# A change to a kernel

A Trainium2 kernel in raw Bass. Each change is traced through the code before it is run; then its result is given, and at the end why.

## The inputs

From the reference program:

~~~python
D_MODEL = 1024
BATCH = 1
SEQ = 512
DEPTH = 1
N_MEM = 256
A_HEADS = 8
HEAD_DIM = 64
A_WIDTH = A_HEADS * HEAD_DIM
IDX_HEADS = 4
IDX_DIM = 64
TOPK_MAX = 256
Q_BLOCK = 128
B_GROUPS = 8
B_WIDTH = D_MODEL - A_WIDTH
CONV_B_WIDTH = 31
MIX_WIDTH = A_WIDTH + B_WIDTH
ROPE_THETA = 500000.0
ROT_DIM = HEAD_DIM // 4
CROSS_HEADS = 4
CROSS_HEAD_DIM = D_MODEL // CROSS_HEADS
D_FF = 2816
FFN_CONV_WIDTH = 3
EPS = 1e-6
IN_SPLITS = (A_WIDTH, HEAD_DIM, HEAD_DIM, IDX_HEADS * IDX_DIM, IDX_DIM, IDX_HEADS, 2 * B_WIDTH)
IN_COLS = sum(IN_SPLITS)
CHUNK = 64
MIX_WIDTH_2 = D_MODEL
LRU_WIDTH = MIX_WIDTH_2 // 2
ATT_WIDTH = MIX_WIDTH_2 - LRU_WIDTH
LRU_BLOCKS = 8
LRU_BLOCK_W = LRU_WIDTH // LRU_BLOCKS
CONV_W = 4
LRU_C = 8.0
ATT_HEADS = 8
ATT_HEAD_DIM = ATT_WIDTH // ATT_HEADS
D_FF_2 = -(-8 * D_MODEL // (3 * 256)) * 256
IN_COLS_2 = 2 * LRU_WIDTH + 3 * ATT_WIDTH
_drawn_inputs = setup_inputs
def setup_inputs(seed=0):
    out = dict(first_inputs(seed))
    for name, value in second_inputs(seed + 1).items():
        if name != "x":
            out[name + "_2"] = value
    return out
def setup_inputs(seed=0):
    import zlib
    import numpy as np
    out = dict(_drawn_inputs(seed))
    spreads = {}
    factors = {'norm_mix_g': 2.844,
     'ln_b_g': 3.506,
     'ln_b_b': 3.075,
     'norm_cross_g': 8.0,
     'norm_mem_g': 8.0,
     'norm_ffn_g': 3.397,
     'ffn_conv_b': 4.715,
     'b_rg_2': 50.956,
     'b_ig_2': 27.656}
    for name, (base, spread) in spreads.items():
        noise = np.random.default_rng([zlib.crc32(name.encode()), seed]).standard_normal(out[name].shape)
        drawn = base * np.exp(spread * noise) if base else spread * noise
        out[name] = __import__('jax').numpy.asarray(drawn.astype(out[name].dtype))
    for name, factor in factors.items():
        out[name] = (out[name] * factor).astype(out[name].dtype)
    return out
~~~

## The kernel

This version passes the check below. Parts that the changes do not touch are left out, as marked.

~~~python
import numpy as np
import concourse.bass as bass
from concourse import mybir
from contextlib import ExitStack
F32 = mybir.dt.float32
F32R = mybir.dt.float32r
I32 = mybir.dt.int32
ALU = mybir.AluOpType
ACT = mybir.ActivationFunctionType
P = 128
T = 512
QB = T // P
D = 1024
KB = D // P
F = 2816
FB = F // P
FH = FB // 2
HALF = 64
A_HEADS = 8
IDX_HEADS = 4
TOPK = 128
MB = 256 // P
X_HEADS = 4
X_KB = 256 // P
TAPS = 31
TAPS_FFN = 3
TAPS_LRU = 4
# ... lines 28 to 34 left out
CHUNK, TILE = {}, {}
_c = _t = 0
for _name, _n in GEMMS:
    CHUNK[_name], TILE[_name] = _c, _t
# ... lines 39 to 52 left out
class Steps:
    def __init__(self, eng, sem):
        self.eng, self.sem, self.at = eng, sem, 0
    def step(self, ins):
        ins.then_inc(self.sem, 1)
# ... lines 58 to 69 left out
def build(nc, w8, w11, xT, memT, mem, positions, params, blockdiag, out):
    ctx = ExitStack()
    with ctx:
        def sb(name, shape, dt=F32, where=ctx):
            return where.enter_context(nc.sbuf_tensor(name, shape, dt))
        def sem(name):
            return ctx.enter_context(nc.semaphore(name))
        sb("to_2048", [P, 224])
        weights_raw = sb("weights_raw", [P, 2, FH * P + P])
        weights_high = sb("weights_high", [P, 2, FH * P + P], F32R)
        weights_low = sb("weights_low", [P, 2, FH * P + P], F32R)
# ... lines 81 to 95 left out
        def col(name, n=0, width=1):
            c = PCOL[name]
            return par[:, c + n:c + n + width]
# ... lines 99 to 104 left out
        best = [small[:, c:c + 8] for c in (19, 70, 78)]
# ... lines 106 to 114 left out
        half_pi = small[:, 45:46]
        sp = small[:, 46:62]
        sb("to_2048_again", [P, 208])
        s12 = ExitStack()
# ... lines 119 to 126 stand in the diff
        kiwi = sb("kiwi", [P, T], where=s1)
        kT = sb("kT", [P, 2, T], where=s1)
        kiT = sb("kiT", [P, 2, T], where=s1)
        v_tok = sb("v_tok", [P, QB, HALF], where=s1)
        wi = sb("wi", [P, QB, IDX_HEADS], where=s1)
        cosine = sb("cosine", [P, T], where=s1)
        mem_row = sb("mem_row", [P, MB * P], where=s1)
# ... lines 134 to 140 stand in the diff
        glu = sb("glu", [P, 4, TAPS + 1 + T], where=s1b)
        gate = sb("gate", [P, 4, T], where=s1b)
        conv = sb("conv", [P, 4, T], where=s1b)
        score = sb("score", [P, 3, T], where=s1b)
# ... lines 145 to 150 left out
        s1.close()
# ... lines 152 to 157 left out
        xmasked = sb("xmasked", [P, 2, MB * P], where=s2)
        xprob = sb("xprob", [P, 3, MB * P], where=s2)
# ... lines 160 to 189 left out
        acc = ctx.enter_context(nc.psum_tensor("acc", [P, 2, T], F32))
        aux = [ctx.enter_context(nc.psum_tensor(f"aux{i}", [P, T], F32)) for i in range(6)]
        chunk_landed = [sem("chunk_landed0"), sem("chunk_landed1")]
        weight_high = sem("weight_high")
        weight_low = sem("weight_low")
        chunk_done = sem("chunk_done")
# ... lines 196 to 207 left out
        params_in = sem("params_in")
# ... lines 209 to 211 left out
        memT_in = sem("memT_in")
# ... lines 213 to 215 left out
        x_sums = sem("x_sums")
        row_ready = sem("row_ready")
        wi_done = sem("wi_done")
# ... lines 219 to 226 stand in the diff
        mem_ready = sem("mem_ready")
        glu_clear = sem("glu_clear")
        angle_ready = sem("angle_ready")
# ... lines 230 to 245 left out
        last_conv_steps = sem("last_conv_steps")
# ... lines 247 to 303 left out
        OP = {"x": 0, "a": 8, "out": 12, "oc": 20, "wo": 28, "h": 36,
              "down": 58, "ylru": 66, "yatt": 70, "out2": 74, "h2": 82}
        HALVES = {"out": 0, "oc": 8, "out2": 16}
        SQ = {"out": 0, "wo": 8, "down": 16, "ylru": 32, "yatt": 36, "out2": 40, "down2": 48}
        RT = {"out": 0, "wo": 1, "down": 2, "ylru": 4, "yatt": 5, "out2": 6, "down2": 7}
# ... lines 309 to 317 stand in the diff
        FIRST_PLAN = [("tile", 0, 0, KB), ("tile", 1, 0, KB), ("tile", 2, 0, 4), ("sum",), ("key_turn", 0),
                      ("spread",), ("wi",), ("query_turn", 0), ("key", 0), ("query", 0), ("tile", 2, 4, KB),
                      ("mem_scale", 0, 4), ("tile", 3, 0, 4), ("query_turn", 1), ("query", 1),
                      ("tile", 3, 4, KB), ("mem_scale", 4, 8)]
# ... lines 322 to 333 stand in the diff
                   13: [("glu", 3), ("best",), ("best",), ("query", 2), ("product", 5)],
                   14: [("best",), ("query", 3), ("product", 6), ("product", 7)],
                   15: [("best",), ("best",), ("query", 4), ("product", 8), ("product", 9)]}
        for n in range(5, 16):
            FIRST_PLAN.append(("tile", n, 0, 4))
            if n >= 13:
                FIRST_PLAN.append(("query_turn", n - 11))
            FIRST_PLAN += [("tile", n, 4, KB)] + BETWEEN[n]
        FILLS = [("fill", n, 4 * half, 4 * half + 4) for n in range(2 * KB) for half in range(2)]
        SECOND = [("second", c, t, 2 * k, 2 * k + 2) for c in range(4) for t in range(2) for k in range(2)]
# ... lines 344 to 350 stand in the diff
                FIRST_PLAN.append(("logits", step))
            FIRST_PLAN += FILLS[:fills // 2 + fills % 2]
            if 2 <= step < len(DSA) + 2:
                FIRST_PLAN.append(("prob", step - 2))
            FIRST_PLAN += FILLS[fills // 2 + fills % 2:fills]
            FILLS = FILLS[fills:]
            if step >= 3:
                FIRST_PLAN.append(("value", step - 3))
            if step < CONV_STEPS:
                FIRST_PLAN += [("tap", i) for i in range(step * len(CONV) // CONV_STEPS,
                                                         (step + 1) * len(CONV) // CONV_STEPS)]
            if step < PRODUCT_STEPS:
                rest = len(PRODUCTS) - 10
                FIRST_PLAN += [("product", 10 + i) for i in range(step * rest // PRODUCT_STEPS,
                                                                  (step + 1) * rest // PRODUCT_STEPS)]
            if step >= 10 and step % A_HEADS == 2:
# ... lines 367 to 381 stand in the diff
        BANKS = [item for item in FIRST_PLAN if item[0] in ("prob", "heads")]
        def turn_bank(*item):
            return aux[2 + BANKS.index(item) % 2]
# ... lines 385 to 390 left out
        CROSS_PLAN.append(CROSS_PLAN.pop(-2))
        halves = [("half", c, t, 2 * k, 2 * k + 2) for c in range(4) for t in range(2) for k in range(2)]
        for step in range(12, 20):
# ... lines 394 to 399 left out
        REC_PLAN += [("tile", 0, 0, KB), ("conv", 0), ("tile", 1, 0, KB), ("conv", 1)]
# ... lines 401 to 414 left out
        for k in range(KB):
            AFTER.setdefault(14 + k, []).append(("whole", k))
        for p in range(1, 4):
            parts = [q for n in range(8 + 3 * p, 11 + 3 * p) for q in pieces(n) if q not in ahead]
            for i in range(8):
# ... lines 420 to 423 left out
                if i == 5:
                    REC_PLAN.append(("turn", p))
        halves = [("half", c, t, 2 * k, 2 * k + 2) for c in range(4) for t in range(2) for k in range(2)]
        for step in range(24, 36):
# ... lines 428 to 430 left out
        REC_PLAN += [("att_square", 3), ("last", 0, 0), ("last", 1, 0), ("att_sum",), ("last", 0, 1),
                     ("last", 1, 1), ("att_spread",), ("last", 0, 2), ("last", 1, 2), ("att_row",)]
        SQUARES = [item for item in REC_PLAN if item[0] in ("square", "att_square")]
# ... lines 434 to 439 stand in the diff
            return (DSA[step][0] + 1) * P
# ... lines 441 to 448 stand in the diff
                if k == 2:
                    sp.dma_start(weights_raw[:, 1, 0:KB * P], w8[1]).then_inc(chunk_landed[1], 16)
# ... lines 451 to 461 stand in the diff
                         w11[bass.ds(2 * m + s, 1)].rearrange("a p n -> (a p) n"), FH * P)
            with sp.Fori(CHUNK["in2"] // 2, CHUNK["down2"] // 2) as m:
                for s in range(2):
                    load(m, s, w8_chunk(2 * m + s - 16), KB * P)
            with sp.Fori(0, 8) as m:
                for s in range(2):
                    load(m + CHUNK["down2"] // 2, s,
                         w11[bass.ds(2 * m + s + 16, 1)].rearrange("a p n -> (a p) n"), FH * P)
            for tt in range(QB):
                sp.wait_ge(out_ready, tt + 1)
                sp.dma_start(out[tt * P:(tt + 1) * P, :], y_tok[:, tt]).then_inc(stored, 16)
            sp.wait_ge(stored, 16 * QB)
        @block.gpsimd
        def _(pool):
            made = [0]
            def then(ins):
                made[0] += 1
                ins.then_inc(consts_ready, 1)
# ... lines 480 to 500 left out
            then(g.affine_select(out=both[:, :, 8:16], in_=both[:, :, 8:16], compare_op=ALU.not_equal,
                                 fill=1.0, base=0, pattern=[[0, 2], [-1, 8]], channel_multiplier=1))
            then(g.affine_select(out=causal[:], in_=causal[:], compare_op=ALU.is_ge, fill=NEG, base=0,
# ... lines 504 to 520 stand in the diff
                j = n[0] if n else 0
                if what == "tile" and n[2] == KB:
                    low_after(j)
                elif what == "fill" and n[2] == KB:
# ... lines 525 to 541 stand in the diff
                    pool.wait_ge(tile_out[s], TILE["in"] // 2 + 2 + b + 1)
                    t = gate[:, b] if s else glu[:, b, TAPS - 1:TAPS - 1 + T]
                    g.tensor_tensor(t, t, row_factor[:], ALU.mult).then_inc(glu_scaled, 1)
                elif what == "glu":
                    pool.wait_ge(glu_gate, j + 1)
                    t = glu[:, j, TAPS - 1:TAPS - 1 + T]
                    g.tensor_tensor(t, t, gate[:, j], ALU.mult).then_inc(glu_ready, 1)
                elif what == "product" and PRODUCTS[j][1] > 0:
                    b = PRODUCTS[j][0]
                    pool.wait_ge(products, j + 1)
                    if adds_before(j):
                        pool.wait_ge(last_conv_steps, adds_before(j))
                    g.tensor_tensor(conv[:, b], conv[:, b], product[:, j % 2], ALU.add
                                    ).then_inc(last_conv_steps, 1)
            for first, end, cols in ((CHUNK["out"] + 6, CHUNK["down"], KB * P),
                                     (CHUNK["down"], CHUNK["in2"], FH * P),
                                     (CHUNK["in2"], CHUNK["in2"] + 2, KB * P)):
                lows(first, end, cols)
            pool.wait_ge(chunk_done, CHUNK["in2"])
            for b in range(QB):
                g.memset(v2[:, b], 0.0).then_inc(v2_clear, 1)
                low(CHUNK["in2"] // 2 + 1 + b // 2, b % 2, KB * P)
            for first, end, cols in ((CHUNK["in2"] + 6, CHUNK["down2"], KB * P),
                                     (CHUNK["down2"], CHUNKS, FH * P)):
                lows(first, end, cols)
        NCONST = 17
        @block.scalar
        def _(act):
            a = nc.scalar
# ... lines 571 to 582 stand in the diff
                act.wait_ge(chunk_landed[s], 16)
                a.copy(weights_high[:, s, 0:KB * P], weights_raw[:, s, 0:KB * P]).then_inc(weight_high, 1)
            def square_x(k):
                if k >= 4:
                    act.wait_ge(x_summed, max(k - 4, 1))
                a.activation(gate[:, k % 4], residual[:, k], ACT.Square).then_inc(x_squared, 1)
# ... lines 589 to 591 left out
            act.wait_ge(params_in, 16)
            for k in range(KB):
                act.wait_ge(x_in[k], 16)
                a.activation(a_high[:, k], residual[:, k], ACT.Copy, scale=col("g_mix", k)
# ... lines 596 to 602 left out
            def tile_ends(n):
                if n < 4:
                    dst = (kiwi[:], qiT[:, 0], qiT[:, 1], kv[:])[n]
                elif n < 12:
                    b = n // 2 - 2
                    dst = gate[:, b] if n % 2 else glu[:, b, TAPS - 1:TAPS - 1 + T]
                else:
                    dst = qT[:, n - 12]
# ... lines 611 to 623 stand in the diff
                    for b in range(MB):
                        at_ = (n - KB) // 4 * T
                        a.activation(vc[:, b, at_:at_ + T], acc[:, b], ACT.Copy,
                                     scale=tok_factor[:, QB + b:QB + b + 1]).then_inc(tile_out[b], 1)
            def conv_product(i):
                b, k = PRODUCTS[i]
                src, weight = glu[:, b, k:k + T], col("conv_w", b * TAPS + k)
                act.wait_ge(glu_ready, b + 1)
                if k == 0:
                    act.wait_ge(glu_clear, 1)
                    ins = a.activation(conv[:, b], src, ACT.Identity, scale=weight, bias=col("conv_b", b))
                else:
                    if adds_before(i - 1):
                        act.wait_ge(last_conv_steps, adds_before(i - 1))
                    ins = a.activation(product[:, i % 2], src, ACT.Copy, scale=weight)
                ins.then_inc(products, 1)
            for what, *n in FIRST_PLAN:
# ... lines 641 to 645 left out
                elif what == "second" and n[1] == 1 and n[3] == 4:
                    q = CHUNK["out"] + j
                    high_next(q // 2, q % 2)
                elif what == "sum":
                    act.wait_ge(x_sums, 1)
                    a.activation(tok_root[:, 0:QB], aux[5][:, 0:QB], ACT.Sqrt, scale=1.0 / D, bias=eps
                                 ).then_inc(token_root, 1)
                elif what == "spread":
                    act.wait_ge(angle_ready, 2)
# ... lines 655 to 664 stand in the diff
                        own.step(a.activation(mem_tok[:, b], mem_tok[:, b], ACT.Square,
                                              accum_out=tok_sum[:, b:b + 1]))
                    own.settle()
                    a.activation(tok_root[:, QB:QB + MB], tok_sum[:, 0:MB], ACT.Sqrt, scale=1.0 / D, bias=eps
                                 ).then_inc(mem_root, 1)
                elif what == "index":
                    act.wait_ge(index_logits, j + 1)
                    w = (INDEX[j][0] + 1) * P
                    a.activation(aux[j % 4][:, 0:w], aux[j % 4][:, 0:w], ACT.Relu,
                                 scale=HALF ** -0.5 * IDX_HEADS ** -0.5).then_inc(rel_ready, 1)
                elif what == "gate":
                    act.wait_ge(glu_scaled, 2 * j + 2)
                    a.activation(gate[:, j], gate[:, j], ACT.Sigmoid).then_inc(glu_gate, 1)
                elif what == "product":
                    conv_product(j)
                elif what == "chosen":
                    act.wait_ge(angle_ready, 3)
                    a.activation(sp[:, 0:4], sp[:, 0:4], ACT.Exp, scale=-1.0).then_inc(softplus_exp, 1)
# ... lines 683 to 693 left out
                elif what == "prob":
# ... lines 695 to 698 left out
                    a.copy(probT[:, j % 2, 0:w], turn_bank(what, j)[:, 0:w]).then_inc(probT_ready, 1)
# ... lines 700 to 704 left out
                elif what == "mean":
                    for b in range(4):
                        act.wait_ge(centred, b + 1)
                        a.activation(gate[:, b], conv[:, b], ACT.Square).then_inc(centred_squared, 1)
# ... lines 709 to 712 left out
                elif what == "ln_spread":
                    for b in range(4):
# ... lines 715 to 717 left out
                        a.copy(a_high[:, 4 + b], conv[:, b]).then_inc(b_high_ready, 1)
# ... lines 719 to 722 left out
            def residual_tile(m, s, n, sq, op, gain, dst):
# ... lines 724 to 728 left out
                a.activation(dst[:, bass.ds(n, 1)], residual[:, bass.ds(n, 1)], ACT.Copy,
                             scale=dcol(gain, n)).then_inc(operand_high, 1)
# ... lines 731 to 735 left out
            def cross_step(step):
# ... lines 737 to 753 left out
                if j >= 0 and j % QB == QB - 1:
                    h = CROSS[j][0]
                    for d in range(2):
                        act.wait_ge(x_heads_done, 2 * h + d + 1)
                        a.copy(o_high[:, 2 * h + d], aux[4 + d][:]).then_inc(operand_high, 1)
# ... lines 759 to 772 left out
            def ffn(name, dst, last_cols, rt, base_):
                def pair(m, n, first=False, cols=KB * P):
# ... lines 775 to 784 left out
                    a.copy(dst[:, bass.ds(n, 1)], work[:, bass.ds(1, 1)]).then_inc(operand_high, 1)
# ... lines 786 to 791 left out
            def down_tile(m, t, s, n, next_cols):
# ... lines 793 to 795 left out
                act.wait_ge(summed, SQ["down"] + 2 * n)
                a.activation(square[:], residual[:, bass.ds(n, 1)], ACT.Square).then_inc(squared, 1)
                a.activation(work[:, bass.ds(0, 1)], residual[:, bass.ds(n, 1)], ACT.Square,
                             scale=dcol("g_final", n)).then_inc(squared, 1)
                a.activation(a_high[:, bass.ds(n, 1)], residual[:, bass.ds(n, 1)], ACT.Copy,
                             scale=both_gains[:, bass.ds(n, 1)]).then_inc(operand_high, 1)
            with act.Fori(0, 3) as i:
                for s in range(2):
                    down_tile(CHUNK["down"] // 2 + 2 * i + s, TILE["down"] // 2 + i, s, 2 * i + s, FH * P)
            for s in range(2):
                down_tile(CHUNK["down"] // 2 + 6 + s, TILE["down"] // 2 + 3, s, 6 + s,
                          FH * P if s == 0 else KB * P)
# ... lines 808 to 818 left out
            def squares(src, n, before_, count, sem_):
                act.wait_ge(sem_, count)
                act.wait_ge(summed, before_)
                a.activation(square[:], src[:, n], ACT.Square).then_inc(squared, 1)
            def high_part(src, block, gain):
                a.activation(y_high[:, block], src, ACT.Copy, scale=gain).then_inc(operand_high, 1)
            def stick_step(step):
                if step % 8 == 3 and 3 < step < 35:
                    p = step // 8 - 1
                    act.wait_ge(stick_heads, 8 * (p + 1))
                    a.copy(q2[:, p], aux[4][:]).then_inc(att_out, 1)
                if step < len(STICK):
# ... lines 831 to 835 left out
                    a.activation(take[:, step % 3, 0:w], aux[sub][:, 0:w], ACT.Sigmoid,
                                 scale=HALF ** -0.5).then_inc(breaks, 1)
                    if step >= 2:
                        act.wait_ge(taken, step - 1)
                    a.activation(stay[:, step % 2, 0:w], aux[sub][:, 0:w], ACT.Sigmoid,
                                 scale=-HALF ** -0.5).then_inc(breaks, 1)
                j = step - 2
                if 0 <= j < len(STICK):
# ... lines 844 to 847 left out
                    a.copy(takeT[:, j % 2, 0:w], aux[2 + j % 2][:, 0:w]).then_inc(takenT_ready, 1)
            for what, *n in REC_PLAN:
# ... lines 850 to 857 left out
                elif what == "gate":
# ... lines 859 to 862 left out
                    a.activation(gates[:, r], aux[2 + (2 * j + r) % 4][:], ACT.Sigmoid,
                                 bias=col(("b_rg", "b_ig")[r], j)).then_inc(lgates_ready, 1)
# ... lines 865 to 912 left out
            def last_tile(m, t, s, n, more=True):
# ... lines 914 to 924 left out
                a.activation(work[:, s], residual[:, bass.ds(n, 1)], ACT.Copy,
                             scale=dcol("g_final2", n)).then_inc(out_scaled, 1)
# ... lines 927 to 934 left out
        def _(dve):
# ... lines 936 to 942 left out
            def add_x(j):
# ... lines 944 to 947 left out
                v.tensor_tensor(square_sum[:], other, gate[:, j % 4], ALU.add).then_inc(x_summed, 1)
            dve.wait_ge(params_in, 16)
# ... lines 950 to 975 left out
            def rope(t, plain, table, bank):
# ... lines 977 to 980 left out
                v.tensor_tensor(t, t, bank, ALU.add).then_inc(roped, 1)
                dve.wait_ge(roped, turned[0])
            def key_rope(t, plain, bank):
# ... lines 984 to 988 left out
                own.step(v.tensor_tensor(t[0:HALF, 0], t[0:HALF, 0], bank[0:HALF], ALU.add))
# ... lines 990 to 992 left out
            def add_residual(s, n, t):
                v.tensor_tensor(residual[:, bass.ds(n, 1)].rearrange("p a n -> p (a n)"), acc[:, s],
                                residual[:, bass.ds(n, 1)].rearrange("p a n -> p (a n)"), ALU.add
                                ).then_inc(tile_out[s], 1)
                dve.wait_ge(tile_out[s], t + 1)
            def by_token(x_, width):
                return x_[:, 0:QB].rearrange("p (b f) -> p b f", f=1).broadcast_to([P, QB, width])
            rows = [score[:, qb - 1, 0:(qb + 1) * P] for qb in range(1, QB)]
            def conv_tap(i):
                b, k = CONV[i]
                src, weight = glu[:, b, k:k + T], col("conv_w", b * TAPS + k)
                if i == 0 or CONV[i - 1][0] != b:
                    dve.wait_ge(glu_ready, b + 1)
                if i:
                    dve.wait_ge(conv_steps, i)
# ... lines 1008 to 1019 stand in the diff
                if what == "sum":
                    dve.wait_ge(token_root, 1)
                    v.reciprocal(tok_factor[:, 0:QB], tok_root[:, 0:QB]).then_inc(x_factor, 1)
                elif what == "spread":
# ... lines 1024 to 1046 left out
                elif what == "index":
# ... lines 1048 to 1051 left out
                    dst, src, weight = score[:, qb - 1, 0:w], aux[j % 4][:, 0:w], wi[:, qb, h:h + 1]
                    if j:
                        dve.wait_ge(rel_used, j)
                    if h == 0:
                        v.tensor_scalar(dst, src, weight, None, ALU.mult).then_inc(rel_used, 1)
# ... lines 1057 to 1064 left out
                elif what == "best":
# ... lines 1066 to 1068 left out
                    for i, row in enumerate(rows):
                        own.settle(lag=2)
                        own.step(v.match_replace(out=row, in_to_replace=best[i], in_values=row,
                                                 imm_value=CHOSEN))
                elif what == "chosen":
                    for row in rows:
# ... lines 1075 to 1077 left out
                elif what == "mem_root":
                    dve.wait_ge(mem_root, 1)
                    v.reciprocal(tok_factor[:, QB:QB + MB], tok_root[:, QB:QB + MB]).then_inc(mem_factor, 1)
                elif what == "mem_spread":
                    dve.wait_ge(mem_spread, 1)
                    v.tensor_copy(mem_row[:], aux[5][:, 0:MB * P]).then_inc(mem_ready, 1)
                    dve.wait_ge(mem_ready, 1)
                elif what == "fill" and n[2] == KB and j < KB:
                    dve.wait_ge(chunk_done, CHUNK["kc"] + j + 1)
                    v.tensor_tensor(kcT[:, j], acc[:, j % 2, 0:MB * P], mem_row[:], ALU.mult
                                    ).then_inc(tile_out[j % 2], 1)
                elif what == "logits":
# ... lines 1090 to 1096 stand in the diff
                    mask = causal[:] if qb == 0 else score[:, qb - 1, 0:w]
                    v.tensor_tensor_reduce(out=masked[:, j % 2, 0:w], in0=aux[h % 2][:, 0:w], in1=mask,
                                           scale=-HALF ** -0.5, scalar=3e38, op0=ALU.add, op1=ALU.min,
                                           accum_out=least[:, j % 2:j % 2 + 1]
# ... lines 1101 to 1120 left out
                elif what == "mean":
                    dve.wait_ge(mean_ready, 1)
                    for b in range(4):
                        v.scalar_tensor_tensor(conv[:, b], aux[5][:], -1.0 / (4 * P), conv[:, b], ALU.mult,
                                               ALU.add).then_inc(centred, 1)
# ... lines 1126 to 1128 left out
                elif what == "ln_spread":
                    dve.wait_ge(centred, 4)
                    dve.wait_ge(ln_spread, 1)
                    for b in range(4):
                        v.tensor_tensor(conv[:, b], conv[:, b], aux[5][:], ALU.mult).then_inc(ln_scaled, 1)
                elif what == "ln_low":
                    for b in range(4):
                        dve.wait_ge(b_high_ready, b + 1)
                        v.tensor_tensor(a_low[:, 4 + b], conv[:, b], a_high[:, 4 + b].bitcast(F32),
                                        ALU.subtract).then_inc(b_low_ready, 1)
                elif what == "second" and n[3] == 4:
                    if n[1]:
                        dve.wait_ge(chunk_done, CHUNK["out"] + j + 1)
# ... lines 1142 to 1151 left out
            def residual_tile(c, t, s, n):
                dve.wait_ge(chunk_done, c)
# ... lines 1154 to 1156 left out
            def add_squares(count, total_, squares, to=None):
                dve.wait_ge(squared, count)
                v.tensor_tensor(total_ if to is None else to, total_, squares, ALU.add).then_inc(summed, 1)
            def low_part(dst, src_high, n, gain, count):
                dve.wait_ge(operand_high, count)
                v.scalar_tensor_tensor(at(dst, n), at(residual, n), gain, at(src_high, n).bitcast(F32),
                                       ALU.mult, ALU.subtract).then_inc(operand_low, 1)
            def second_half(name, to, gain, dst_high, dst_low):
                own.then(v.memset(aux[5][:], 0.0))
                for n in range(KB):
                    if n % 2:
                        dve.wait_ge(chunk_done, CHUNK[name] + 4 + n // 2 + 1)
# ... lines 1169 to 1177 left out
            def cross_step(step):
# ... lines 1179 to 1193 left out
                if j >= 0 and j % QB == QB - 1:
                    for d in range(2):
                        n = 2 * CROSS[j][0] + d
                        dve.wait_ge(operand_high, OP["oc"] + n + 1)
                        v.tensor_tensor(o_low[:, n], aux[4 + d][:], o_high[:, n].bitcast(F32),
                                        ALU.subtract).then_inc(operand_low, 1)
            for what, n, *span in CROSS_PLAN:
                if what == "query" and span[1] == KB:
                    dve.wait_ge(chunk_done, CHUNK["qc"] + n + 1)
                    v.tensor_tensor(qcT[:, n], acc[:, n % 2], row_factor[:], ALU.mult
                                    ).then_inc(tile_out[n % 2], 1)
                elif what == "half" and span[2] == 4:
                    if span[0]:
                        dve.wait_ge(chunk_done, CHUNK["oc"] + n + 1)
# ... lines 1208 to 1213 left out
            def ffn(name, dst_high, dst_low, op, base, taps):
                def pair(i):
                    t = TILE[name] // 2 + i
                    dve.wait_ge(chunk_done, CHUNK[name] + 2 * i + 1)
                    dst = gated[:, TAPS_FFN - 1:TAPS_FFN - 1 + T] if taps else work[:, 0]
                    ins = v.tensor_tensor(dst, acc[:, 0], row_factor[:], ALU.mult)
                    ins.then_inc(tile_out[0], 1)
                    if taps:
# ... lines 1222 to 1227 left out
                        v.scalar_tensor_tensor(work[:, 0], gated[:, 0:T], dcol("fconv_w", c), work[:, 0],
                                               ALU.mult, ALU.add).then_inc(gate_ready, 1)
                    dve.wait_ge(chunk_done, CHUNK[name] + 2 * i + 2)
                    v.tensor_tensor(work[:, 1], acc[:, 1], row_factor[:], ALU.mult).then_inc(tile_out[1], 1)
# ... lines 1232 to 1258 left out
            def down(i):
                for s in range(2):
                    n = 2 * i + s
                    residual_tile(CHUNK["down"] + 2 * n + 2, TILE["down"] // 2 + i, s, n)
# ... lines 1263 to 1265 left out
                    dve.wait_ge(summed, SQ["down"] + 2 * n + 2)
            own.run(0, KB // 2, 0, down)
            dve.wait_ge(root_ready, RT["down"] + 1)
            v.reciprocal(first_factor, tok_root[:, 0:QB]).then_inc(factor_ready, 1)
            dve.wait_ge(factor_ready, RT["down"] + 1)
            dve.wait_ge(sums_ready, RT["down"] + 2)
            own.then(v.tensor_tensor(scaled_sum, aux[1][:, 0:QB], first_factor, ALU.mult))
            v.tensor_tensor(scaled_sum, scaled_sum, first_factor, ALU.mult).then_inc(rescaled, 1)
            dve.wait_ge(root_ready, RT["down"] + 2)
# ... lines 1275 to 1277 left out
            dve.wait_ge(factor_spread, RT["down"] + 2)
# ... lines 1279 to 1282 left out
            def out_of(n, dst):
                dve.wait_ge(chunk_done, CHUNK["in2"] + n + 1)
                v.tensor_tensor(dst, acc[:, n % 2], row_factor[:], ALU.mult).then_inc(tile_out[n % 2], 1)
                dve.wait_ge(tile_out[n % 2], TILE["in2"] // 2 + n // 2 + 1)
            dve.wait_ge(blockdiag_in, 16)
            def low_of(src, block, gain, count):
                dve.wait_ge(operand_high, count)
                v.scalar_tensor_tensor(y_low[:, block], src, gain, y_high[:, block].bitcast(F32), ALU.mult,
                                       ALU.subtract).then_inc(operand_low, 1)
# ... lines 1292 to 1307 left out
            for what, *n in REC_PLAN:
                j = n[0] if n else 0
                body = lru_in[:, j % 4, TAPS_LRU - 1:TAPS_LRU - 1 + T]
                if what == "conv":
                    for k in range(TAPS_LRU - 1, -1, -1):
                        src, weight = lru_in[:, j, k:k + T], col("lconv_w", j * TAPS_LRU + k)
# ... lines 1314 to 1322 left out
                elif what == "tile" and n[2] == KB:
                    p, kind = (j - 8) // 3, (j - 8) % 3
                    if j < 8:
                        dst = lru_in[:, j, TAPS_LRU - 1:TAPS_LRU - 1 + T] if j < 4 else lru_gate[:, j - 4]
                    else:
                        dst = (vT2[:], q2[:, p], k2[:, p])[kind]
# ... lines 1329 to 1331 left out
                elif what == "half" and n[3] == 4:
                    if n[1]:
                        dve.wait_ge(chunk_done, CHUNK["out2"] + j + 1)
# ... lines 1335 to 1337 left out
                elif what == "before":
                    dve.wait_ge(tanh_ready, j + 1)
                    v.tensor_scalar(inverse_sum[:, j], body, 1.0, None, ALU.add).then_inc(tanh_used, 1)
# ... lines 1341 to 1395 left out
            for n in range(KB):
                if n % 2:
                    dve.wait_ge(chunk_done, CHUNK["out2"] + 4 + n // 2 + 1)
# ... lines 1399 to 1402 left out
                v.tensor_tensor(aux[5][:] if n < KB - 1 else square_sum[:], aux[5][:], square[:], ALU.add
# ... lines 1404 to 1418 left out
                                ).then_inc(out_ready, 1)
        @block.tensor
        def _(pe):
# ... lines 1422 to 1428 stand in the diff
            def chunk(m, s, blocks, bank, operand, k0=0, start=True, stop=True, ready=None, cols=T,
                      first=0, opens=0, closes=None):
                pe.wait_ge(weight_low, 2 * m + s + 1)
                high, low = operand
                closes = (FH if blocks == FH else KB) - 1 if closes is None else closes
                for k in range(first, blocks):
                    if ready is not None:
                        pe.wait_ge(operand_low, ready + k + 1)
                    wide = slice(k * P, (k + 1) * P)
                    passes = ((weights_high, high), (weights_high, low), (weights_low, high))
                    for n, (w, x_) in enumerate(passes):
                        last = t_.matmul(acc[:, bank, 0:cols], w[:, s, wide], x_[:, k0 + k, 0:cols],
                                         start=start and k == opens and n == 0,
                                         stop=stop and k == closes and n == 2)
                if blocks == closes + 1:
                    last.then_inc(chunk_done, 1)
            def free(bank, t):
                pe.wait_ge(tile_out[bank], t)
            def gemm_pair(name, i, operand, cols=T):
# ... lines 1448 to 1465 left out
            def sum_features(count, src, bank):
                pe.wait_ge(summed, count)
# ... lines 1468 to 1484 left out
            def first_tiles():
                order = [(0, 0), (1, 0), (0, 1), (1, 1)] + [(k, s) for k in range(2, KB) for s in range(2)]
                for k, s in order:
                    pe.wait_ge(weight_high, s + 1)
# ... lines 1489 to 1491 left out
                for k in range(KB):
                    pe.wait_ge(operand_low, OP["x"] + k + 1)
                    for s in range(2):
                        t_.matmul(acc[:, s], weights_high[:, s, k * P:(k + 1) * P], a_low[:, k], start=False,
                                  stop=False)
                for s in range(2):
                    pe.wait_ge(weight_low, s + 1)
                    for k in range(KB):
                        last = t_.matmul(acc[:, s], weights_low[:, s, k * P:(k + 1) * P], a_high[:, k],
                                         start=False, stop=k == KB - 1)
                    last.then_inc(chunk_done, 1)
            def in_tile(n, k, end):
# ... lines 1504 to 1506 left out
                chunk(m, s, end, s, A, first=k)
            def blocks_of(src, bank):
                for b in range(QB):
                    last = t_.transpose(bank[:, b * P:(b + 1) * P], src[:, b * P:(b + 1) * P], ident[:])
                return last
# ... lines 1512 to 1536 stand in the diff
                at = BANKS.index(item)
                if at >= 2:
                    kind, j = BANKS[at - 2]
                    if kind == "heads":
# ... lines 1541 to 1543 left out
            def half_tile(name, kind, c, t, k0, end, operand, block0, sem_, before_):
# ... lines 1545 to 1547 left out
                pe.wait_ge(weight_low, q + 1)
                high, low = operand
                for k in range(k0, end):
                    pe.wait_ge(sem_, before_(k))
                    wide = slice((4 * t + k) * P, (4 * t + k + 1) * P)
                    for n, (w, x_) in enumerate(((weights_high, high), (weights_high, low),
                                                 (weights_low, high))):
                        last = t_.matmul(acc[:, t], w[:, q % 2, wide], x_[:, block0 + k],
                                         start=k == 0 and n == 0, stop=k == 3 and n == 2)
                if end == 4:
                    last.then_inc(chunk_done if t else half_done, 1)
            for what, *n in FIRST_PLAN:
# ... lines 1560 to 1574 left out
                elif what == "key_turn":
# ... lines 1576 to 1578 left out
                    src = (kiwi, kv)[j][0:HALF]
# ... lines 1580 to 1647 left out
                elif what == "mean":
                    pe.wait_ge(conv_steps, len(CONV))
                    pe.wait_ge(last_conv_steps, adds_before(len(PRODUCTS)))
# ... lines 1651 to 1728 left out
            def down(name, n, t, s, ready=None, between=None):
# ... lines 1730 to 1746 left out
            def two_factors():
                pe.wait_ge(factor_ready, RT["down"] + 2)
# ... lines 1749 to 1760 left out
            def stick_step(step):
                if step < len(STICK):
# ... lines 1763 to 1769 left out
                    w, rows = (qb + 1) * P, slice(sub * HALF, (sub + 1) * HALF)
# ... lines 1771 to 1865 left out
def _column_blocks(w, starts, width=P):
    rows = w.shape[0] // P
# ... lines 1868 to 1875 left out
def kernel(**a):
# ... lines 1877 to 1894 left out
    for gate, up in ((a["w_gate"][0], a["w_up"][0]), (ffn_in2[:, :F], ffn_in2[:, F:])):
# ... lines 1896 to 1924 left out
    memT = a["mem"][0].T.reshape(KB, P, MB * P).transpose(1, 0, 2)
# ... lines 1926 to 1938 left out
~~~

## The check

Each version is built for the chip and then run in the instruction-level simulator with its race detector on. The run must end, and the outputs must be finite and agree with the reference within bounds. A version can fail by a data race, a semaphore race, a deadlock, NaN or inf, wrong values, a read of memory that it has not written, or a refusal by the build. The simulator fills memory that was never written with NaN and refuses most reads of bytes that still belong to an earlier tile.

## Change 1, to the kernel above

~~~diff
--- before.py
+++ after.py
@@ -119,8 +119,7 @@
         kcT = sb("kcT", [P, KB, MB * P], where=s12)
         vc = sb("vc", [P, MB, D], where=s12)
         s1 = ExitStack()
-        m_high = sb("m_high", [P, KB, MB * P], F32R, s1)
-        m_low = sb("m_low", [P, KB, MB * P], F32R, s1)
+        m_raw = sb("m_raw", [P, KB, MB * P], where=s1)
         qT = sb("qT", [P, 4, T], where=s1)
         qiT = sb("qiT", [P, 2, T], where=s1)
         kv = sb("kv", [P, T], where=s1)
@@ -134,7 +133,6 @@
         sine = sb("sine", [P, T], where=s1)
         s1a = ExitStack()
         sb("not_early", [P, 4 * (TAPS + 1 + T) + 8 * T + 3 * T + 2 * T], where=s1a)
-        mem_raw = sb("mem_raw", [P, KB, MB * P], where=s1a)
         mem_tok = sb("mem_tok", [P, MB, D], where=s1a)
         s1a.close()
         s1b = ExitStack()
@@ -219,8 +217,6 @@
         wi_out = sem("wi_out")
         v_done = sem("v_done")
         mem_scaled = sem("mem_scaled")
-        mem_high = sem("mem_high")
-        mem_low = sem("mem_low")
         mem_root = sem("mem_root")
         mem_factor = sem("mem_factor")
         mem_spread = sem("mem_spread")
@@ -309,9 +305,8 @@
         DSA = [(qb, h) for qb in range(QB) for h in range(A_HEADS)]
         CROSS = [(h, qb) for h in range(X_HEADS) for qb in range(QB)]
         STICK = [(p, qb, sub) for p in range(4) for qb in range(QB) for sub in range(2)]
-        SHARED_TAPS = 9
-        PRODUCTS = [(1, k) for k in range(SHARED_TAPS)] + [(0, k) for k in range(TAPS)]
-        CONV = [(n, k) for n in (2, 3) for k in range(TAPS)] + [(1, k) for k in range(SHARED_TAPS, TAPS)]
+        PRODUCTS = [(n, k) for n in range(2) for k in range(TAPS)]
+        CONV = [(n, k) for n in (2, 3) for k in range(TAPS)]
         INDEX = [(qb, 2 * half + i) for half in range(2) for qb in range(1, QB) for i in range(2)]
         def adds_before(i):
             return sum(k > 0 for _, k in PRODUCTS[:i])
@@ -322,12 +317,12 @@
         for n in range(len(INDEX)):
             FIRST_PLAN += [("index", n)] + ([("tile", 4, 2 * (n // 3), 2 * (n // 3) + 2)] if n % 3 == 2 else [])
         FIRST_PLAN += [("causal",), ("glu_scale", 0)]
-        BETWEEN = {5: [("key_turn", 1), ("glu_scale", 1), ("mem_high", 0, 4), ("mem_low", 0, 2), ("best",),
+        BETWEEN = {5: [("key_turn", 1), ("glu_scale", 1), ("best",),
                        ("key", 1), ("v",), ("mem_root",)],
-                   6: [("glu_scale", 2), ("gate", 0), ("mem_high", 4, 8), ("mem_low", 2, 4), ("best",)],
+                   6: [("glu_scale", 2), ("gate", 0), ("best",)],
                    7: [("glu_scale", 3), ("glu", 0), ("best",), ("best",), ("mem_spread",)],
-                   8: [("glu_scale", 4), ("gate", 1), ("mem_low", 4, 6), ("best",)],
-                   9: [("glu_scale", 5), ("glu", 1), ("best",), ("mem_low", 6, 8)],
+                   8: [("glu_scale", 4), ("gate", 1), ("best",)],
+                   9: [("glu_scale", 5), ("glu", 1), ("best",)],
                    10: [("glu_scale", 6), ("gate", 2), ("best",), ("best",), ("product", 0), ("product", 1)],
                    11: [("glu_scale", 7), ("glu", 2), ("best",), ("product", 2)],
                    12: [("gate", 3), ("best",), ("product", 3), ("product", 4)],
@@ -344,7 +339,7 @@
         FIRST_PLAN += FILLS[:1] + [("query_turn", 5), ("best",), ("query", 5), ("chosen",)]
         FILLS = FILLS[1:]
         FILLS_AT = (1, 1, 2, 1, 2, 1, 2, 1, 1, 1, 2, 1, 1, 1, 2, 1, 1, 1, 1, 0, 1, 1, 1, 0, 1, 0, 1, 0, 1, 0, 1, 0)
-        CONV_STEPS, PRODUCT_STEPS = 25, 24
+        CONV_STEPS, PRODUCT_STEPS = 21, 22
         for step in range(len(DSA) + 3):
             fills = FILLS_AT[step] if step < len(DSA) else 0
             if step < len(DSA):
@@ -367,15 +362,15 @@
                 FIRST_PLAN.append(("norm", step // A_HEADS - 1))
             if step >= 11 and step % A_HEADS == 3 and step < len(DSA):
                 FIRST_PLAN += [("heads", step // A_HEADS - 1), ("heads_out", step // A_HEADS - 1)]
-            if step == 25:
+            if step == 23:
                 FIRST_PLAN.append(("mean",))
+            if step == 24:
+                FIRST_PLAN.append(("variance",))
             if step == 26:
-                FIRST_PLAN.append(("variance",))
-            if step == 28:
                 FIRST_PLAN.append(("ln_spread",))
-            if step == 29:
+            if step == 27:
                 FIRST_PLAN.append(("ln_low",))
-            if step >= 31:
+            if step >= 29:
                 FIRST_PLAN += SECOND[:1]
                 SECOND = SECOND[1:]
         FIRST_PLAN += SECOND[:2] + [("heads", 3), ("heads_out", 3)] + SECOND[2:]
@@ -434,6 +429,8 @@
         def squares_before(*item):
             return SQ["ylru"] + SQUARES.index(item)
         SPREAD = 4
+        def splits(q):
+            return 1 + 2 * KB * (q == CHUNK["out"])
         def w8_chunk(c):
             return w8[bass.ds(c, 1)].rearrange("a p n -> (a p) n")
         def w_of(step):
@@ -441,8 +438,8 @@
         block = ctx.enter_context(nc.Block())
         @block.sync
         def _(sp):
-            def load(m, s, src, cols):
-                sp.wait_ge(weight_low, 2 * m + s - 1)
+            def load(m, s, src, cols, used=weight_low):
+                sp.wait_ge(used, 2 * m + s - 1)
                 sp.dma_start(weights_raw[:, s, 0:cols], src).then_inc(chunk_landed[s], 16)
             sp.dma_start(weights_raw[:, 0, 0:KB * P], w8[0]).then_inc(chunk_landed[0], 16)
             for k in range(KB):
@@ -451,11 +448,14 @@
                 sp.dma_start(residual[:, k], xT[:, k]).then_inc(x_in[k], 16)
             for s in range(2):
                 load(1, s, w8[2 + s], KB * P)
-            sp.dma_start(mem_raw[:], memT).then_inc(memT_in, 16)
+            sp.dma_start(m_raw[:], memT).then_inc(memT_in, 16)
             sp.dma_start(mem_tok[:], mem).then_inc(mem_in, 16)
-            with sp.Fori(2, CHUNK["down"] // 2) as m:
-                for s in range(2):
-                    load(m, s, w8_chunk(2 * m + s), KB * P)
+            for first, end, used in ((2, CHUNK["kc"] // 2 + 1, weight_low),
+                                     (CHUNK["kc"] // 2 + 1, CHUNK["out"] // 2 + 1, chunk_done),
+                                     (CHUNK["out"] // 2 + 1, CHUNK["down"] // 2, weight_low)):
+                with sp.Fori(first, end) as m:
+                    for s in range(2):
+                        load(m, s, w8_chunk(2 * m + s), KB * P, used)
             with sp.Fori(0, 8) as m:
                 for s in range(2):
                     load(m + CHUNK["down"] // 2, s,
@@ -504,17 +504,18 @@
                                  pattern=[[-1, P]], channel_multiplier=1))
             then(g.affine_select(out=strict[:], in_=strict[:], compare_op=ALU.is_gt, fill=NEG, base=0,
                                  pattern=[[-1, P]], channel_multiplier=1))
-            def low(m, s, cols):
+            def low(m, s, cols, count=1):
                 pool.wait_ge(weight_high, 2 * m + s + 1)
                 g.tensor_tensor(weights_low[:, s, 0:cols], weights_raw[:, s, 0:cols],
                                 weights_high[:, s, 0:cols].bitcast(F32), ALU.subtract
-                                ).then_inc(weight_low, 1)
+                                ).then_inc(weight_low, count)
             def lows(first, end, cols):
                 with pool.Fori(first // 2, end // 2) as m:
                     for s in range(2):
                         low(m, s, cols)
             def low_after(q):
-                low((q + 2) // 2, q % 2, KB * P)
+                if not CHUNK["kc"] <= q + 2 < CHUNK["out"]:
+                    low((q + 2) // 2, q % 2, KB * P, splits(q + 2))
             low(0, 0, KB * P)
             low(0, 1, KB * P)
             for what, *n in FIRST_PLAN:
@@ -525,17 +526,6 @@
                     low_after(CHUNK["kc"] + j)
                 elif what == "second" and n[1] == 1 and n[3] == 4:
                     low_after(CHUNK["out"] + j)
-                elif what == "mem_scale":
-                    for k in range(*n):
-                        pool.wait_ge(memT_in, 16)
-                        pool.wait_ge(params_in, 16)
-                        g.tensor_scalar(mem_raw[:, k], mem_raw[:, k], col("g_mem", k), None, ALU.mult
-                                        ).then_inc(mem_scaled, 1)
-                elif what == "mem_low":
-                    for k in range(*n):
-                        pool.wait_ge(mem_high, k + 1)
-                        g.tensor_tensor(m_low[:, k], mem_raw[:, k], m_high[:, k].bitcast(F32), ALU.subtract
-                                        ).then_inc(mem_low, 1)
                 elif what == "glu_scale":
                     b, s = j // 2, j % 2
                     pool.wait_ge(row_ready, 1)
@@ -571,12 +561,15 @@
             own = Steps(act, act_steps)
             act.dma_start(par[:, 0:PCOLS], params).then_inc(params_in, 16)
             act.dma_start(sine[:].bitcast(I32), positions.partition_broadcast(P)).then_inc(positions_in, 16)
-            def high(m, s, cols=KB * P):
+            def high(m, s, cols=KB * P, count=1):
                 act.wait_ge(chunk_landed[s], 16 * (m + 1))
                 act.wait_ge(chunk_done, 2 * m + s - 1)
-                a.copy(weights_high[:, s, 0:cols], weights_raw[:, s, 0:cols]).then_inc(weight_high, 1)
+                a.copy(weights_high[:, s, 0:cols], weights_raw[:, s, 0:cols]).then_inc(weight_high, count)
             def high_next(m, s, cols=KB * P):
                 high(m + 1, s, cols)
+            def high_after(q):
+                if not CHUNK["kc"] <= q + 2 < CHUNK["out"]:
+                    high(q // 2 + 1, q % 2, count=splits(q + 2))
             def tile_done(m, s):
                 act.wait_ge(chunk_done, 2 * m + s + 1)
             def first_high(s):
@@ -611,13 +604,13 @@
                 tile_done(n // 2, n % 2)
                 if n < 4:
                     a.copy(dst, acc[:, n % 2]).then_inc(tile_out[n % 2], 1)
-                    high_next(n // 2, n % 2)
+                    high_after(n)
                 else:
-                    high_next(n // 2, n % 2)
+                    high_after(n)
                     a.copy(dst, acc[:, n % 2]).then_inc(tile_out[n % 2], 1)
             def fill_ends(n):
                 q = CHUNK["kc"] + n
-                high_next(q // 2, q % 2)
+                high_after(q)
                 if n >= KB and n % 4 == 3:
                     act.wait_ge(chunk_done, q + 1)
                     act.wait_ge(mem_factor, 1)
@@ -655,10 +648,11 @@
                     own.step(a.activation(sine[:], sine[:], ACT.Sin))
                     a.activation(cosine[:], cosine[:], ACT.Sin, bias=half_pi, scale=-1.0
                                  ).then_inc(tables_ready, 1)
-                elif what == "mem_high":
+                elif what == "mem_scale":
+                    act.wait_ge(memT_in, 16)
                     for k in range(*n):
-                        act.wait_ge(mem_scaled, k + 1)
-                        a.copy(m_high[:, k], mem_raw[:, k]).then_inc(mem_high, 1)
+                        a.activation(m_raw[:, k], m_raw[:, k], ACT.Copy, scale=col("g_mem", k)
+                                     ).then_inc(mem_scaled, 1)
                 elif what == "mem_root":
                     act.wait_ge(mem_in, 16)
                     for b in range(MB):
@@ -1008,12 +1002,8 @@
                 if k == 0:
                     ins = v.tensor_scalar(aux[5][:], src, weight, col("conv_b", b), ALU.mult, ALU.add)
                 else:
-                    sofar = aux[5][:]
-                    if b == 1 and k == SHARED_TAPS:
-                        dve.wait_ge(last_conv_steps, adds_before(SHARED_TAPS))
-                        sofar = conv[:, b]
                     dst = conv[:, b] if k == TAPS - 1 else aux[5][:]
-                    ins = v.scalar_tensor_tensor(dst, src, weight, sofar, ALU.mult, ALU.add)
+                    ins = v.scalar_tensor_tensor(dst, src, weight, aux[5][:], ALU.mult, ALU.add)
                 ins.then_inc(conv_steps, 1)
             for what, *n in FIRST_PLAN:
                 j = n[0] if n else 0
@@ -1090,7 +1080,7 @@
                     qb, h = DSA[j]
                     w = (qb + 1) * P
                     if j == 0:
-                        dve.wait_ge(mem_low, KB)
+                        dve.wait_ge(mem_root, 1)
                     dve.wait_ge(logits, j + 1)
                     if j >= 2:
                         dve.wait_ge(prob_raw, j - 1)
@@ -1422,7 +1412,6 @@
             t_ = nc.tensor
             A = (a_high, a_low)
             B = (b_high, b_low)
-            M = (m_high, m_low)
             O = (o_high, o_low)
             Y = (y_high, y_low)
             H = (h_high, h_low)
@@ -1512,25 +1501,26 @@
             def memory(n, k, end):
                 q = CHUNK["kc"] + n
                 if n == 0 and k == 0:
-                    pe.wait_ge(mem_low, KB)
+                    pe.wait_ge(mem_scaled, KB)
+                pe.wait_ge(chunk_landed[q % 2], 16 * (q // 2 + 1))
                 if n < KB:
                     if k == 0:
                         free(n % 2, TILE["kc"] // 2 + n // 2)
-                    chunk(q // 2, q % 2, end, q % 2, M, cols=MB * P, first=k)
+                    for i in range(k, end):
+                        last = t_.matmul(acc[:, n % 2, 0:MB * P], weights_raw[:, q % 2, i * P:(i + 1) * P],
+                                         m_raw[:, i], start=i == 0, stop=i == KB - 1)
+                    if end == KB:
+                        last.then_inc(chunk_done, 1)
                     return
                 part = n % 4
                 if part == 0 and k == 0:
                     for b in range(MB):
                         free(b, TILE["vc"] // 2 + (n - KB) // 4)
-                pe.wait_ge(weight_low, q + 1)
                 i = k // 4
                 for b in range(MB):
-                    rows, wide = slice(b * P, (b + 1) * P), slice(i * T, (i + 1) * T)
-                    for p_, (w, x_) in enumerate(((weights_high, m_high), (weights_high, m_low),
-                                                  (weights_low, m_high))):
-                        last = t_.matmul(acc[:, b], x_[:, 2 * part + i, rows], w[:, q % 2, wide],
-                                         start=part == 0 and i == 0 and p_ == 0,
-                                         stop=part == 3 and i == 1 and p_ == 2)
+                    last = t_.matmul(acc[:, b], m_raw[:, 2 * part + i, b * P:(b + 1) * P],
+                                     weights_raw[:, q % 2, i * T:(i + 1) * T], start=part == 0 and i == 0,
+                                     stop=part == 3 and i == 1)
                 if i:
                     last.then_inc(chunk_done, 1)
             def bank_free(*item):
~~~

### Trace

1. Hunks in diff order.
- Buffers: `m_high`/`m_low` (16 KiB) become `m_raw` F32 (8 KiB) in s1. `mem_raw` leaves s1a, so `mem_tok` starts 8 KiB lower in it.
- Semaphores `mem_high` and `mem_low` go.
- `PRODUCTS` is now blocks 0, 1 and `CONV` blocks 2, 3, 62 entries each. `BETWEEN` loses its memory items.
- `CONV_STEPS` is 21 and `PRODUCT_STEPS` 22. `mean`, `variance`, `ln_spread` and `ln_low` move to steps 23, 24, 26, 27, and `SECOND` starts at step 29 instead of 31.
- `splits(q)`, `load(..., used)`, and three `Fori` ranges on SP.
- Pool: `low` takes a count, `low_after` skips the kc/vc chunks, and the memory work goes.
- ACT: `high_after` skips the same chunks; `mem_scale` runs here in place.
- DVE: the shared tap goes; the first logits wait on `mem_root`.
- PE: `memory` multiplies `weights_raw` by `m_raw` in plain F32, into acc banks 0 and 1.

2. Space and aliasing. s1 shrinks by 8 KiB. `not_early` covers 4·544 + 8·512 + 3·512 + 2·512 = 8832 words. The s1b buffers in view take 2176 + 2048 + 2048 + 1536 = 7808; the rest are declared in left-out lines. Could an s1b buffer be written while `mem_tok` is read? ACT squares `mem_tok`, settles, then increments `mem_root`; DVE's first masked write follows `dve.wait_ge(mem_root, 1)`. The visible writer is ordered. Offsets in s2 against s1 also move, but most of those declarations are left out.

3. `m_raw`. One DMA increments `memT_in` by 16. ACT waits for that and has waited for `params_in` at its start. `mem_scale` items (0,4) and (4,8) give 8 increments, and PE waits `mem_scaled >= KB` = 8. Each `m_raw[:, k]` is read and written once by ACT, so no two ACT instructions depend on each other. Written before read, in order.

4. Operands. For n < 8, lhsT is raw [128,128] and rhs `m_raw[:, i]` [128,256], output 256 columns. For n >= 8, lhsT is [128,128] and rhs [128,512], output 512 fp32, one bank. Both operands are F32 in SBUF and the output is in PSUM. The shapes match the old products.

5. Weight counts. The 16 input tiles and 16 fills suggest in = 0..15, kc = 16..23, vc = 24..31, out = 32; the `GEMMS` lines are left out. After chunk 15, `weight_high` and `weight_low` stand at 16. Chunks 16..31 are skipped. Chunk 32 gets 1 + 2·8 = 17, making 33 = q+1; chunk 33 makes 34. Pool's `low` for chunk 32 waits `weight_high >= 33`, which agrees. The overview of the Trainium skill gives compute semaphores increments of 1. Whether a single increment of 17 is refused is not settled by the printed lines.

6. Raw slot reuse. Chunk 17 waits `weight_low >= 16`. Chunk 18 waits `chunk_done >= 17`, so PE has finished chunk 16 in that slot; matmuls complete in program order. Chunk 32 waits `chunk_done >= 31`, chunk 33 waits 32, and chunk 34 waits `weight_low >= 33`, the low of chunk 32. PE waits `chunk_landed[0] >= 144` for q=16, exactly the ninth load of slot 0. No later load of the slot can start before its use, so each wait has one meaning.

7. Convolution. Is a product buffer overwritten early where block 1 starts? i=31 writes `conv[:, 1]`; i=32 waits `adds_before(31)` = 30, and `product[0]` was last used by i=30, the 30th add. i=33 also waits 30, and `product[1]` was last used by i=29. Pool at j=32 waits products 33, which covers the i=31 write. Taps end at step 20 and products at step 21 (22·52//22 = 52), before `mean` at 23. PE's waits for 62 taps and 60 adds can be met there.

8. Does moving `SECOND` to step 29 still place it after all fills? `FILLS` has 16·2 = 32 items; one leaves before the loop. `FILLS_AT` by eights sums to 11, 10, 6 and 4, together 31. The last eight are 1,0,1,0,1,0,1,0 at steps 24..31. So step 24 holds ("fill",14,0,4), step 26 ("fill",14,4,8), step 28 ("fill",15,0,4), and step 30 ("fill",15,4,8).

Formerly `step >= 31` put the first second-half item after step 30. Now step 29 appends `("second", 0, 0, 0, 2)` between the two halves of fill 15.

9. What that item touches. `memory(15, ...)` has part 3: for both b it accumulates in `acc[:, b]`, stopping only when i == 1, at step 30. The vc group opened at n=12 is therefore open in banks 0 and 1 at step 29. `half_tile` for c=0, t=0 writes `acc[:, 0]` with `start=k == 0`. That is bank 0, which holds the unfinished value sums.

10. Can PE reach that matmul? The visible wait `weight_low >= 33` can be met: chunk 32's load and high need only `chunk_done >= 31`, reached at step 26. The last of the operands come from `ln_low` at step 27. The three lines of `half_tile` before this wait are left out. In the passing version, though, ACT evacuates bank 0 of fill 15 with `tile_out[b]`, and the matmul following at step 31 overwrites that bank. The visible operand and weight waits do not order that read: ACT makes chunk 33's high before the copy in `fill_ends(15)`. A race-free version needs a wait that covers the evacuation, its own or a later one on ACT's work, and PE's usual one is `free(bank, t)` on `tile_out`.

11. Follow that wait at step 29. `tile_out[0]` reaches the out base only after ACT's copy for n=15. ACT first does `act.wait_ge(chunk_done, q + 1)` with q=31, that is 32. The 32nd `chunk_done` comes from the last matmul of ("fill",15,4,8), which sits behind the blocked item in PE's program order. PE waits for ACT and ACT for PE, on every schedule. SP's load of chunk 33 also stops on `chunk_done >= 32`.

Were no bank wait there, on a chip `start=True` would overwrite bank 0's value sums, and fill 15's second half would be added to the wrong data, giving wrong values.

12. Weighing. The raw-weight bookkeeping, `m_raw` and the convolution split hold. The certain fault is the plan order: a second-half tile claims acc bank 0 before the last fill that must release it. With the bank wait that the passing order calls for, this is forecast to end as a circular wait; another failure is the fallback if the left-out lines hold no such wait. A refusal of the increment of 17 is a smaller possibility.

Verdict before the run: it deadlocks (chance of passing: 4 in 100).

### Result

The version deadlocked.

~~~text
DeadlockException: Deadlock detected!
simulate(): machine quiescent with 10 timeline(s) still parked — deadlock:
  Core 0: PE waits for ACT, ACT waits for DVE, DVE waits for PE.
  The program has branches, so an instruction said to be still to come may never run.
  Core 0: PE is stuck at I-5156 (EventSemaphore, just before kernel.py:1545): tile_out0 (Sem105) is 13 and must be >= 14. ACT I-1207 (Activation, kernel.py:619) would add 1, but comes 5 instructions after I-1200, where ACT is stuck; 45 more instructions would add to it.
  Core 0: ACT is stuck at I-1200 (EventSemaphore, just before kernel.py:685): logits_masked (Sem173) is 30 and must be >= 31. DVE I-8902 (ISA, kernel.py:1088) would add 1, but comes 2 instructions after I-2955, where DVE is stuck; 1 more instruction would add to it.
  Core 0: DVE is stuck at I-2955 (EventSemaphore, just before kernel.py:1088): logits (Sem172) is 30 and must be >= 31. PE I-5165 (Matmult, kernel.py:1611) would add 1, but comes 7 instructions after I-5156, where PE is stuck; 1 more instruction would add to it.
  Core 0: SP is stuck at I-8793 (FusedRegOps, just before kernel.py:443): chunk_done (Sem104) is 31 and must be >= 32. PE I-5
~~~

## Trying a fix

Steps 8 to 11 found this. PE holds at `tile_out0` 13 of 14 in step 29's item; ACT and DVE are caught one item earlier than forecast, at the 31st `logits_masked` and `logits`. SP's cut line shows `chunk_done` 31 of 32. Both fill halves must precede `SECOND`.

~~~diff
--- before.py
+++ after.py
@@ -371,5 +371,5 @@
             if step == 27:
                 FIRST_PLAN.append(("ln_low",))
-            if step >= 29:
+            if step >= 31:
                 FIRST_PLAN += SECOND[:1]
                 SECOND = SECOND[1:]
~~~

Step 30 now issues its logits and ("fill",15,4,8) before any second-half item, so `chunk_done` reaches 32, ACT can release both acc banks, and chunk 33 can load. The increment of 17 was accepted, and the earlier steps ran. Four items fall in steps 31 to 34, as in the passing version. What remains is a hidden fault in later code: s2 offsets against the s1 buffers that moved, or a weight count past chunk 32. Both look less likely than a pass. Chance of passing: 86 in 100.

The patched version passed the check.

The pass confirms the order and, in build and simulator, the increment of 17 and the later counts and offsets that the forecast left open; the patched version was not run on a chip. The patch cures the fault and gives up the earlier start of `SECOND`. At step 30 the last fill is also appended before `SECOND`, so `if step >= 30:` would likely serve, but no run tested it.

## Why change 1 failed

In PE's program, whatever leads to the release of an accumulation bank must come before the next claim on it, links through other engines included. The rule follows from in-order issue and the `tile_out` waits. Before the change, `if step >= 31:` kept it. The semaphore waits are in the program, so a chip would hang as well (not run). The Trainium skill's page on debugging hangs names unsatisfiable waits as a cause.

The trace in hindsight. The forecast of a deadlock was right. Steps 8 and 9 decided it: the second-half item lies between the two halves of fill 15 and claims bank 0.

Step 11 is false in "ACT first does `act.wait_ge(chunk_done, q + 1)`": `fill_ends` calls `high_after(q)` first, which waits on `chunk_landed[1]`. ACT reaches neither. "PE waits for ACT and ACT for PE" leaves out DVE, the middle of the reported cycle, so "one item earlier than forecast" in the section on the fix holds for ACT alone.

Step 1 overstates one point: `BETWEEN` loses only its `mem_high` and `mem_low` items, and keeps `mem_root` and `mem_spread`. The bank wait in steps 10 and 11 was inferred, since those lines of `half_tile` are left out; the message confirms it. The build doubt of step 5 is settled for build and simulator. The conditional wrong values of step 11 do not arise, and the patched version's order removes them too.

To carry over. When a change moves items in a shared issue plan, list the last use of each PSUM bank by the earlier phase, and check that every PE instruction on which its release depends, also through waits of other engines, precedes the new claimant in PE's order.
